# A change to a kernel

A Trainium2 kernel in Tile. Each change is traced through the code before it is run; then its result is given, and at the end why.

## The inputs

From the reference program:

~~~python
D_MODEL = 2048
BATCH = 1
SEQ = 512
DEPTH = 1
GRID_W = 64
CTX_LEN = 256
D_HGRN = 1024
HGRN_HEADS = 8
HGRN_HEAD_DIM = D_HGRN // HGRN_HEADS
CHUNK = 64
D_POOL = 512
POOL_WINDOWS = (2, 4, 8, 16)
POOL_GROUP = D_POOL // len(POOL_WINDOWS)
D_CONV = 512
D_FF = 5632
D_IN = 5 * D_HGRN + D_POOL + 3 * D_CONV
ALPHA = (2 * DEPTH) ** 0.25
BETA = (8 * DEPTH) ** -0.25
EPS = 1e-6
F_MIN = 1e-30
F32 = jnp.float32
kernel_name = 'hybrid_hgrn2_pool_shortconv_dit'
_first_inputs = setup_inputs
_narrow_inputs = setup_inputs
_drawn_inputs = setup_inputs
def setup_inputs(seed: int = 0):
    key = jax.random.key(seed)
    ks = iter(jax.random.split(key, 24))
    def nrm(shape, s):
        return s * jax.random.normal(next(ks), shape, F32)
    D = D_MODEL
    return {
        'x': nrm((BATCH, SEQ, D), 1.0),
        'c': nrm((BATCH, D), 1.0),
        'ctx': nrm((BATCH, CTX_LEN, D), 1.0),
        'c_ctx': nrm((D,), 1.0),
        'w_ada': nrm((DEPTH, D, 6 * D), 0.5 * D ** -0.5),
        'b_ada': nrm((DEPTH, 6 * D), 0.01),
        'w_in': nrm((DEPTH, D, D_IN), D ** -0.5),
        'lb_logits': nrm((2, DEPTH, D_HGRN), 0.5),
        'hgrn_norm_w': 1.0 + nrm((DEPTH, D_HGRN), 0.02),
        'pool_w': nrm((DEPTH, len(POOL_WINDOWS), POOL_GROUP, POOL_GROUP), POOL_GROUP ** -0.5),
        'pool_scale': 1.0 + nrm((DEPTH, D_POOL), 0.1),
        'conv_w': nrm((DEPTH, 3, D_CONV), 3 ** -0.5),
        'w_out': nrm((DEPTH, D, D), BETA * D ** -0.5),
        'ln1_g': 1.0 + nrm((DEPTH, D), 0.02),
        'ln1_b': nrm((DEPTH, D), 0.02),
        'w_up': nrm((DEPTH, D, 2 * D_FF), D ** -0.5),
        'ffn_conv_w': nrm((DEPTH, 3, D_FF), 3 ** -0.5),
        'ffn_conv_b': nrm((DEPTH, D_FF), 0.01),
        'w_down': nrm((DEPTH, D_FF, D), BETA * D_FF ** -0.5),
        'ln2_g': 1.0 + nrm((DEPTH, D), 0.02),
        'ln2_b': nrm((DEPTH, D), 0.02),
    }
def setup_inputs(seed=0):
    import zlib
    import numpy as np
    out = dict(_first_inputs(seed))
    spreads = {}
    factors = {'ctx': 29.852,
     'c_ctx': 8.0,
     'b_ada': 8.0,
     'hgrn_norm_w': 167.369,
     'pool_scale': 30.467,
     'ln1_g': 22.132,
     'ln1_b': 21.603,
     'ffn_conv_b': 200.0,
     'ln2_g': 23.742,
     'ln2_b': 24.108,
     'w_up': 3.088,
     'ffn_conv_w': 3.788,
     'w_down': 3.095}
    for name, (base, spread) in spreads.items():
        noise = np.random.default_rng([zlib.crc32(name.encode()), seed]).standard_normal(out[name].shape)
        drawn = base * np.exp(spread * noise) if base else spread * noise
        out[name] = jnp.asarray(drawn.astype(out[name].dtype))
    for name, factor in factors.items():
        out[name] = (out[name] * factor).astype(out[name].dtype)
    return out
def setup_inputs(seed=0):
    out = dict(_narrow_inputs(seed))
    wider = {'hgrn_norm_w': 3.13, 'pool_scale': 3.13, 'conv_w': 6.85, 'ln2_g': 3.21, 'ln2_b': 3.18}
    for name, times in wider.items():
        mean = out[name].mean()
        out[name] = (mean + times * (out[name] - mean)).astype(out[name].dtype)
    return out
def setup_inputs(seed=0):
    import zlib
    import numpy as np
    out = dict(_drawn_inputs(seed))
    spreads = {}
    factors = {}
    for name, (base, spread) in spreads.items():
        noise = np.random.default_rng([zlib.crc32(name.encode()), seed]).standard_normal(out[name].shape)
        drawn = base * np.exp(spread * noise) if base else spread * noise
        out[name] = jnp.asarray(drawn.astype(out[name].dtype))
    for name, factor in factors.items():
        out[name] = (out[name] * factor).astype(out[name].dtype)
    return out
~~~

## The kernel

This version passes the check below. Parts that the changes do not touch are left out, as marked.

~~~python
from contextlib import ExitStack
import numpy as np
import concourse.bass as bass
import concourse.tile as tile
from concourse import mybir
from concourse.masks import make_identity
F32 = mybir.dt.float32
F32R = mybir.dt.float32r
U8 = mybir.dt.uint8
AF = mybir.ActivationFunctionType
ALU = mybir.AluOpType
PSUM = bass.MemoryType.PSUM
P = 128
D = 2048
KT = D // P
L = 512
LC = 256
NTT = L // P
H = 8
DH = 1024
DFF = 5632
NFF = DFF // P
ALPHA = 2.0 ** 0.25
EPS = 1e-6
F_MIN = 1e-30
LEVELS = (1, 2, 4, 8, 16, 32, 64)
POOL_WINDOWS = (2, 4, 8, 16)
ADA_BLOCKS = (1, 1, 2, 4, 4, 4)
K_BLOCKS = (1, 1, 2, 4, 4, 4)
AHEAD = 600
SPLIT_PAIRS = 3
PORTIONS = (14, 14, 12, 4)
def vw(ap, dims, off=0):
    return bass.AP(tensor=ap.tensor, offset=ap.offset + off,
                   ap=[list(ap.ap[0])] + [list(d) for d in dims])
# ... lines 36 to 55 left out
class Kernel:
    def __init__(self, ctx, tc, I, out):
        self.tc, self.nc, self.I, self.out = tc, tc.nc, I, out
        self.ctx = ctx
        self.persist = ctx.enter_context(tc.tile_pool(name="persist", bufs=1))
        self.ps = ctx.enter_context(tc.tile_pool(name="ps", bufs=1, space=PSUM))
        self.ahead = 0
    def mmbank(self, name, dt=F32):
        return self.ps.tile([P, 512], dt, name=name, tag="mm", bufs=5)
    def glbank(self, name):
        return self.ps.tile([P, 512], F32, name=name, tag="gl", bufs=3)
    def a2(self, name, dt=F32R, n=512):
        return self.persist.tile([P, n], dt, name=name, tag="a2", bufs=34)
    def wload(self, name, src, n, cols, split=True, lo_engine=None):
        nc = self.nc
        with self.tc.high_priority(offset=self.ahead):
            raw = self.persist.tile([P, n, cols], F32, name=f"wr_{name}", tag="wr", bufs=3)
            nc.sync.dma_start(out=raw, in_=src.rearrange("(k p) c -> p k c", p=P))
            if not split:
                return raw
            hi = self.persist.tile([P, n, cols], F32R, name=f"wh_{name}", tag="wh", bufs=2)
            lo = self.persist.tile([P, n, cols], F32R, name=f"wl_{name}", tag="wl", bufs=2)
            nc.scalar.copy(out=hi, in_=raw)
            (lo_engine or nc.vector).tensor_tensor(out=lo, in0=raw, in1=hi.bitcast(F32), op=ALU.subtract)
        return hi, lo
    def mm3(self, out, st, mv, start, stop):
        mm = self.nc.tensor.matmul
        mm(out=out, lhsT=st[0], rhs=mv[0], start=start, stop=False)
        mm(out=out, lhsT=st[0], rhs=mv[1], start=False, stop=False)
        mm(out=out, lhsT=st[1], rhs=mv[0], start=False, stop=stop)
    def rstd(self, pool, var_ap, name, tag, n=1, scale=None):
        nc = self.nc
        t = pool.tile([P, n], F32, name=f"{name}_e", tag=f"{tag}_e", bufs=2)
        if scale is None:
            nc.vector.tensor_scalar(out=t, in0=var_ap, scalar1=EPS, scalar2=None, op0=ALU.add)
        else:
            nc.vector.tensor_scalar(out=t, in0=var_ap, scalar1=scale, scalar2=EPS,
                                    op0=ALU.mult, op1=ALU.add)
        r = pool.tile([P, n], F32, name=f"{name}_r", tag=f"{tag}_r", bufs=2)
        nc.gpsimd.tensor_tensor(out=r, in0=t, in1=self.mhalf[:, 0:n], op=ALU.pow)
        return r
    def affine(self, y, mv, r, g, b):
        nc = self.nc
        nc.vector.scalar_tensor_tensor(out=y, in0=y, scalar=mv[:, 0:1], in1=g, op0=ALU.subtract, op1=ALU.mult)
        nc.vector.scalar_tensor_tensor(out=y, in0=y, scalar=r, in1=b, op0=ALU.mult, op1=ALU.add)
    def setup(self):
        nc, I, pp = self.nc, self.I, self.persist
        self.ident = pp.tile([P, P], F32, name="ident")
        make_identity(nc, self.ident)
        self.ones = pp.tile([P, 32], F32, name="ones")
        nc.vector.memset(self.ones, 1.0)
        self.ones_r = pp.tile([P, P], F32R, name="ones_r")
        nc.scalar.copy(out=self.ones_r, in_=vw(self.ones[:, :], [[0, 4], [1, 32]]))
        self.mhalf = pp.tile([P, 4], F32, name="mhalf")
        nc.vector.memset(self.mhalf, -0.5)
        self.zero = pp.tile([P, 1], F32, name="zero")
        nc.vector.memset(self.zero, 0.0)
        self.cols = {}
    def columns(self, pool, parts, name):
        nc = self.nc
        n = sum(a.shape[0] for _, a in parts)
        rows = pool.tile([n, P], F32, name=f"rows_{name}", tag="rows", bufs=1)
        o = 0
        for _, a in parts:
# ... lines 120 to 123 left out
        col = self.persist.tile([P, n], F32, name=f"col_{name}")
# ... lines 125 to 129 left out
    def setup_columns1(self, pool):
        nc, I, pp = self.nc, self.I, self.persist
# ... lines 132 to 137 left out
        sg = pool.tile([P, 2 * KT], F32, name="sg_c")
        nc.scalar.activation(out=sg, in_=cc, func=AF.Sigmoid)
        self.csil = pp.tile([P, 2 * KT], F32, name="csil")
        nc.vector.tensor_tensor(out=self.csil, in0=cc, in1=sg, op=ALU.mult)
        self.cpad = pool.tile([P, KT, 32], F32, name="cpad")
# ... lines 143 to 145 left out
    def setup_columns2(self, pool):
        nc, I, pp = self.nc, self.I, self.persist
        f = lambda a: a.rearrange("(n p) -> n p", p=P)
        self.sel = pp.tile([P, 8], F32, name="sel")
        nc.sync.dma_start(out=self.sel, in_=I["k_sel"])
        self.columns(pool, [("b_ada", f(I["b_ada"][0])),
                            ("lb", I["lb_logits"].rearrange("a b (n p) -> (a b n) p", p=P)),
                            ("norm_w", f(I["hgrn_norm_w"][0])),
                            ("pool_scale", f(I["pool_scale"][0]))], "a")
    def setup_columns3(self, pool):
        nc, I, pp = self.nc, self.I, self.persist
        f = lambda a: a.rearrange("(n p) -> n p", p=P)
        self.masks = pp.tile([P, 7, P], U8, name="masks")
        mf = pool.tile([P, 7, P], F32, name="masks_f", tag="xn", bufs=2)
# ... lines 160 to 164 left out
        e = pp.tile([P, 2 * H], F32, name="lb_e")
        mx = pool.tile([P, 2 * H], F32, name="lb_mx")
# ... lines 167 to 169 left out
        s = pool.tile([P, 2 * H], F32, name="lb_s")
        nc.vector.tensor_copy(out=s, in_=e)
        nc.vector.reciprocal(out=s, in_=s)
        pr = pool.tile([P, 2 * H], F32, name="lb_p")
        nc.vector.tensor_tensor(out=pr, in0=e, in1=s, op=ALU.mult)
        self.lb = pp.tile([P, 2 * H], F32, name="lb_lo")
        nc.vector.tensor_tensor(out=self.lb, in0=pr, in1=pr, op=ALU.subtract)
        self.oml = pp.tile([P, 2 * H], F32, name="lb_oml")
        nc.vector.tensor_scalar(out=self.oml, in0=self.lb, scalar1=-1.0, scalar2=1.0,
                                op0=ALU.mult, op1=ALU.add)
    def norm_in(self, src, tiles, rp, name):
        nc = self.nc
        for t, chunks in enumerate(tiles):
            st = rp.tile([P, 4, 6], F32, name=f"st_{name}{t}", tag="st", bufs=2)
            for q, xs in enumerate(chunks):
                nc.vector.bn_stats(out=st[:, q], in_=xs)
            mv = rp.tile([P, 2], F32, name=f"mv_{name}{t}", tag="mv", bufs=2)
            nc.vector.bn_aggr(out=mv, in_=st)
            r = self.rstd(rp, mv[:, 1:2], f"ln_{name}{t}", "ln")
            nmr = rp.tile([P, 1], F32, name=f"nmr_{name}{t}", tag="nmr", bufs=2)
# ... lines 190 to 196 left out
    def load_in(self, xp, rp):
        nc = self.nc
        last = xp.tile([P, NTT, 512], F32, name="x_last", tag="s0", bufs=1)
        self.xn = []
        for t in range(NTT):
            chunks = []
            for j in range(4):
                c = self.a2(f"xn_{t}_{j}", F32) if j < 3 else last[:, t]
                nc.sync.dma_start(out=c, in_=self.I["x"][0, t * P:(t + 1) * P, 512 * j:512 * j + 512])
                chunks.append(c)
            self.xn.append(chunks)
    def load_ctx(self, rp):
        nc = self.nc
        self.cn = []
        for t in range(LC // P):
            chunks = []
            for j in range(4):
                c = (self.a2(f"cn_{t}_{j}", F32) if j < 2 else
                     rp.tile([P, 512], F32, name=f"cn_{t}_{j}", tag="hc", bufs=18))
                nc.sync.dma_start(out=c, in_=self.I["ctx"][0, t * P:(t + 1) * P, 512 * j:512 * j + 512])
                chunks.append(c)
            self.cn.append(chunks)
    def ada_first(self, rp, k0, n):
# ... lines 220 to 223 left out
        for q in range(KT // kp):
            pieces = []
            for s in range(2):
                if n == 1:
                    raw = self.a2(f"ada_{k0}_{q}_{s}", F32).rearrange("p (k c) -> p k c", k=kp)
                else:
                    pool, tag = ((self.xp, "k"), (rp, "xn"))[s]
                    raw = pool.tile([P, kp, nf], F32, name=f"ada_{k0}_{q}_{s}", tag=tag, bufs=2)
# ... lines 232 to 240 left out
        sb = rp.tile([P, nf], F32, name=f"adas_{k0}", tag="adas", bufs=1)
# ... lines 242 to 253 left out
    def modulate1(self, xp, rp, k0, n):
        nc = self.nc
        m = lambda k, i: self.mods1[:, 4 * k + i:4 * k + i + 1]
        tmp = xp.tile([P, n, L], F32, name=f"tx_{k0}", tag="v", bufs=2)
# ... lines 258 to 269 left out
        tmp = rp.tile([P, n, LC], F32, name=f"tc_{k0}", tag="tc", bufs=1)
# ... lines 271 to 278 left out
        h = rp.tile([P, n, LC], F32R, name=f"hch_{k0}", tag="hc", bufs=18)
        l = rp.tile([P, n, LC], F32R, name=f"hcl_{k0}", tag="hc", bufs=18)
        nc.scalar.copy(out=h, in_=tmp)
        nc.gpsimd.tensor_tensor(out=l, in0=tmp, in1=h.bitcast(F32), op=ALU.subtract)
        for e in range(n):
            self.hch.append(h[:, e])
            self.hcl.append(l[:, e])
    def proj_T(self, banks, wt, kts, hi, lo, first, last, shared=False):
        wh, wl = wt
        for j, k in enumerate(kts):
            for h in range(2):
                self.mm3(banks[h], (wh[:, j, h * P:(h + 1) * P], wl[:, j, h * P:(h + 1) * P]),
                         (hi[k], lo[k]),
                         start=(first and j == 0 and (h == 0 or not shared)),
                         stop=(last and j == len(kts) - 1 and (h == 1 or not shared)))
    def proj_N(self, banks, wt, kts, hi, lo, ntt, first, last):
        wh, wl = wt
        for j, k in enumerate(kts):
            for t in range(ntt):
                tk = slice(t * P, (t + 1) * P)
                self.mm3(banks[t // 2][:, (t % 2) * 256:(t % 2) * 256 + 256],
                         (hi[k][:, tk], lo[k][:, tk]), (wh[:, j, :], wl[:, j, :]),
                         start=(first and j == 0 and t % 2 == 0),
                         stop=(last and j == len(kts) - 1 and t % 2 == 1))
    def ramp(self, xp, rp):
        nc, w = self.nc, self.I["w_in"][0]
        self.mods1 = rp.tile([P, KT * 4], F32, name="mods1")
# ... lines 306 to 310 left out
        T0 = [xp.tile([P, 2, L], F32, name=f"T_{h}", tag="t", bufs=2) for h in range(2)]
        V0 = xp.tile([P, NTT, 256], F32, name="v_0", tag="v", bufs=2)
        accC = [[rp.tile([P, 512], F32, name=f"accC_{d}_{p}") for p in range(4)] for d in range(2)]
        accV = [rp.tile([P, 512], F32, name=f"accV_{p}") for p in range(4)]
        def put(dst, src, first):
            if first:
                nc.scalar.copy(out=dst, in_=src)
            else:
                nc.vector.tensor_tensor(out=dst, in0=src, in1=dst, op=ALU.add)
# ... lines 320 to 322 left out
        def advance(k_end):
            while ada and ada[0][0] < k_end:
                b = ada.pop(0)
                if b[0] > 0:
                    self.ada_first(rp, *b)
                for k in range(b[0], b[0] + b[1], 2):
                    self.modulate1(xp, rp, k, min(2, b[1]))
        k0 = 0
        for kb, nk in enumerate(K_BLOCKS):
# ... lines 332 to 338 left out
            for ty in range(3):
                for p in range(4):
                    c0 = DH * (1 + ty) + 256 * p
                    wt = self.wload(f"r_{kb}_{ty}_{p}", w[k0 * P:(k0 + nk) * P, c0:c0 + 256], nk, 256)
                    if ty == 0:
                        if p == 0:
                            b = [self.mmbank(f"rv_{kb}_{i}") for i in range(2)]
                            self.proj_N(b, wt, kts, self.hxh, self.hxl, NTT, True, True)
                            for i in range(2):
                                put(V0[:, 2 * i:2 * i + 2].rearrange("p a b -> p (a b)"), b[i], first)
                        b = self.mmbank(f"rcv_{kb}_{p}")
                        self.proj_N([b], wt, kts, self.hch, self.hcl, LC // P, True, True)
                        put(accV[p], b, first)
                    else:
                        d = ty - 1
                        if p == 0:
                            b = [self.mmbank(f"rx_{kb}_{d}_{i}") for i in range(2)]
                            self.proj_T(b, wt, kts, self.hxh, self.hxl, True, True)
                            for i in range(2):
                                put(T0[i][:, 1 - d], b[i], first)
                        b = self.mmbank(f"rc_{kb}_{d}_{p}")
                        self.proj_T([b[:, 0:LC], b[:, LC:512]], wt, kts, self.hch, self.hcl, True, True, shared=True)
                        put(accC[d][p], b, first)
            k0 += nk
        self.S0 = xp.tile([P, 2, H, P], F32, name="S0", tag="s0", bufs=1)
        for p in range(4):
            kc = [None, None]
            for d in range(2):
                z = accC[d][p]
                kp = rp.tile([P, 2, 512], F32, name=f"ckp_{d}_{p}", tag="xn", bufs=2)
# ... lines 369 to 371 left out
                for h in range(2):
# ... lines 373 to 376 left out
                    if d == 0:
# ... lines 378 to 381 left out
                        nc.vector.tensor_tensor(out=ks, in0=ks, in1=pr[:, h * LC + 1:(h + 1) * LC], op=ALU.mult)
                    else:
                        nc.vector.tensor_tensor_scan(
                            out=pr[:, h * LC:h * LC + LC - 1], data0=z[:, h * LC:h * LC + LC - 1],
# ... lines 386 to 389 left out
                for i in range(4):
                    nc.tensor.transpose(out=pt[:, i * P:(i + 1) * P], in_=k[:, i * P:(i + 1) * P], identity=self.ident)
                nc.scalar.copy(out=z, in_=pt)
                pst = self.glbank(f"cst_{d}_{p}")
                for h in range(2):
                    for i in range(2):
                        nc.tensor.matmul(out=pst[:, h * P:(h + 1) * P], lhsT=z[:, (2 * h + i) * P:(2 * h + i + 1) * P],
                                         rhs=accV[p][:, i * 256 + h * P:i * 256 + (h + 1) * P],
                                         start=(i == 0), stop=(i == 1))
                nc.scalar.copy(out=self.S0[:, d, 2 * p:2 * p + 2].rearrange("p a b -> p (a b)"), in_=pst[:, 0:256])
        return T0, V0
    def gate_f(self, s, col):
        nc = self.nc
        nc.vector.tensor_scalar(out=s, in0=s, scalar1=self.oml[:, col:col + 1], scalar2=self.lb[:, col:col + 1],
                                op0=ALU.mult, op1=ALU.add)
        nc.vector.tensor_scalar(out=s, in0=s, scalar1=F_MIN, scalar2=None, op0=ALU.max)
    def gate_k(self, s, col):
        self.nc.scalar.activation(out=s, in_=s, func=AF.Copy, scale=self.oml[:, col:col + 1])
    def gates(self, zsrc, T, K, d, col):
        nc = self.nc
        nc.scalar.activation(out=K[:, d], in_=zsrc, func=AF.Sigmoid, scale=-1.0)
        nc.scalar.activation(out=T[:, 1 - d], in_=zsrc, func=AF.Sigmoid)
        self.gate_f(T[:, 1 - d], col)
        self.gate_k(K[:, d], col)
    def proj_x(self, name, c0, natural=False):
        w = self.I["w_in"][0]
        b = [self.mmbank(f"px_{name}_{i}") for i in range(2)]
        for q in range(4):
            wt = self.wload(f"x_{name}_{q}", w[512 * q:512 * q + 512, c0:c0 + 256], 4, 256)
            self.background()
            kts = list(range(4 * q, 4 * q + 4))
            if natural:
                self.proj_N(b, wt, kts, self.hxh, self.hxl, NTT, q == 0, q == 3)
            else:
                self.proj_T(b, wt, kts, self.hxh, self.hxl, q == 0, q == 3)
        return b
    def heads(self, xp, gp, T0, V0):
        nc = self.nc
        for p in range(4):
            qs, Qs, gs = [], [], []
            b = self.proj_x(f"q{p}", 256 * p)
            for h in range(2):
                sg = gp.tile([P, L], F32, name=f"sq_{p}_{h}", tag="sig", bufs=1)
                nc.scalar.activation(out=sg, in_=b[h], func=AF.Sigmoid)
                q = gp.tile([P, L], F32, name=f"q_{p}_{h}", tag="q", bufs=2)
                nc.vector.tensor_tensor(out=q, in0=b[h], in1=sg, op=ALU.mult)
                qs.append(q)
            if p == 0:
                T, V = T0, V0
            else:
                V = xp.tile([P, NTT, 256], F32, name=f"v_{p}", tag="v", bufs=2)
                b = self.proj_x(f"v{p}", DH + 256 * p, natural=True)
                for i in range(2):
                    nc.scalar.copy(out=V[:, 2 * i:2 * i + 2].rearrange("p a b -> p (a b)"), in_=b[i])
            b = self.proj_x(f"g{p}", 4 * DH + 256 * p)
            for h in range(2):
                g = gp.tile([P, L], F32, name=f"g_{p}_{h}", tag="gs", bufs=2)
                nc.scalar.activation(out=g, in_=b[h], func=AF.Sigmoid)
                nc.vector.tensor_tensor(out=g, in0=b[h], in1=g, op=ALU.mult)
                gs.append(g)
            if p > 0:
                T = [xp.tile([P, 2, L], F32, name=f"T_{2 * p + h}", tag="t", bufs=2) for h in range(2)]
            K = [xp.tile([P, 2, L], F32, name=f"K_{2 * p + h}", tag="k", bufs=2) for h in range(2)]
# ... lines 453 to 458 left out
            for h in range(2):
                Q = gp.tile([P, 2, L], F32, name=f"Q_{p}_{h}", tag="Q", bufs=2)
                nc.vector.tensor_tensor(out=Q, in0=vw(qs[h][:, :], [[0, 2], [1, L]]), in1=T[h], op=ALU.mult)
                Qs.append(Q)
            steps = [self.gla(gp, 2 * p + h, qs[h], Qs[h], K[h], T[h], V[:, :, h * P:(h + 1) * P], gs[h])
                     for h in range(2)]
# ... lines 465 to 469 left out
    def gla(self, gp, hd, q, Q, K, T, V, gs):
        nc = self.nc
        A = gp.tile([P, L], F32, name=f"A_{hd}", tag="A", bufs=2)
        A3 = A.rearrange("p (c t) -> p c t", c=4)
        Qa, Ka = Q[:, :, :], K[:, :, :]
        T2 = gp.tile([P, 2, L // 2], F32, name=f"T2_{hd}", tag="T2", bufs=2)
        cur, ts_, oth, tso = T[:, :, :], L, T2[:, :, :], L // 2
        n = L
        for li, m in enumerate(LEVELS):
            nb = L // (2 * m)
            kc = gp.tile([P, L], F32, name=f"kc_{hd}_{m}", tag="kc", bufs=2)
# ... lines 481 to 483 left out
            for c in range(4):
                nc.tensor.matmul(out=pl[:, c * P:(c + 1) * P], lhsT=kc[:, c * P:(c + 1) * P],
                                 rhs=vw(Qa, [[2 * m, 64 // m], [L + m, 2], [1, m]], c * P), start=True, stop=True)
            if li == 0:
                nc.scalar.copy(out=A, in_=pl)
                kd = gp.tile([P, L], F32, name=f"kd_{hd}", tag="kc", bufs=2)
                nc.gpsimd.tensor_tensor(out=kd, in0=K[:, 0], in1=K[:, 1], op=ALU.add)
                pd = self.glbank(f"dg_{hd}")
                for c in range(4):
                    nc.tensor.matmul(out=pd[:, c * P:(c + 1) * P], lhsT=kd[:, c * P:(c + 1) * P],
                                     rhs=q[:, c * P:(c + 1) * P], start=True, stop=True)
                self.put_masked(A3, pd, 0)
            else:
                self.put_masked(A3, pl, li)
            qv = vw(Qa, [[2 * m, nb], [L + m, 2], [1, m]])
            nc.vector.tensor_tensor(out=qv, in0=qv, in1=vw(cur, [[2, nb], [ts_ - 1, 2], [0, m]], 1), op=ALU.mult)
            kf = vw(Ka, [[2 * m, nb], [1, m]])
            kb = vw(Ka, [[2 * m, nb], [1, m]], L + m)
            nc.gpsimd.tensor_tensor(out=kf, in0=kf, in1=vw(cur, [[2, nb], [0, m]], ts_ + 1), op=ALU.mult)
            nc.gpsimd.tensor_tensor(out=kb, in0=kb, in1=vw(cur, [[2, nb], [0, m]]), op=ALU.mult)
            nc.vector.tensor_tensor(out=vw(oth, [[tso, 2], [1, nb]]), in0=vw(cur, [[ts_, 2], [2, nb]]),
                                    in1=vw(cur, [[ts_, 2], [2, nb]], 1), op=ALU.mult)
            cur, ts_, oth, tso = oth, tso, cur, ts_
            yield
        kT = gp.tile([P, 2, 3, P], F32, name=f"kT_{hd}", tag="kT", bufs=1)
        S = gp.tile([P, 2, 3, P], F32, name=f"S_{hd}", tag="S", bufs=1)
        states = [[None] * 4, [None] * 4]
        for d in range(2):
            pk = self.glbank(f"kTp_{hd}_{d}")
            for i in range(3):
                nc.tensor.transpose(out=pk[:, i * P:(i + 1) * P], in_=K[:, d, (i + d) * P:(i + d + 1) * P],
                                    identity=self.ident)
            nc.scalar.copy(out=kT[:, d].rearrange("p a b -> p (a b)"), in_=pk[:, 0:3 * P])
            pu = self.glbank(f"U_{hd}_{d}")
            for i in range(3):
                nc.tensor.matmul(out=pu[:, i * P:(i + 1) * P], lhsT=kT[:, d, i], rhs=V[:, i + d], start=True, stop=True)
            order = (0, 1, 2) if d == 0 else (2, 1, 0)
            prev = self.S0[:, d, hd]
            states[d][0 if d == 0 else 3] = prev
            for i in order:
                c = i + d
                nc.vector.scalar_tensor_tensor(out=S[:, d, i], in0=prev, scalar=vw(cur, [[1, 1]], (1 - d) * ts_ + c),
                                               in1=pu[:, i * P:(i + 1) * P], op0=ALU.mult, op1=ALU.add)
                prev = S[:, d, i]
                states[d][c + 1 if d == 0 else c - 1] = prev
        po = self.glbank(f"o_{hd}")
        for c in range(4):
            tk = slice(c * P, (c + 1) * P)
            nc.tensor.matmul(out=po[:, tk], lhsT=A[:, tk], rhs=V[:, c], start=True, stop=False)
            nc.tensor.matmul(out=po[:, tk], lhsT=Q[:, 1, tk], rhs=states[0][c], start=False, stop=False)
            nc.tensor.matmul(out=po[:, tk], lhsT=Q[:, 0, tk], rhs=states[1][c], start=False, stop=True)
        ss = gp.tile([P, 4], F32, name=f"ss_{hd}", tag="ss", bufs=2)
        sq = gp.tile([P, P], F32, name=f"sqr_{hd}", tag="sqr", bufs=1)
# ... lines 537 to 539 left out
        on = gp.tile([P, L], F32, name=f"on_{hd}", tag="sig", bufs=1)
        for c in range(4):
            nc.vector.tensor_scalar(out=on[:, c * P:(c + 1) * P], in0=po[:, c * P:(c + 1) * P],
                                    scalar1=r[:, c:c + 1], scalar2=None, op0=ALU.mult)
        pt = self.glbank(f"oT_{hd}")
        for c in range(4):
            nc.tensor.transpose(out=pt[:, c * P:(c + 1) * P], in_=on[:, c * P:(c + 1) * P], identity=self.ident)
        o = gp.tile([P, L], F32, name=f"ot_{hd}", tag="o", bufs=16)
        nc.vector.scalar_tensor_tensor(out=o, in0=pt, scalar=self.cols["norm_w"][:, hd:hd + 1], in1=gs,
                                       op0=ALU.mult, op1=ALU.mult)
        self.o[hd] = o
    def put_masked(self, A3, pl, i):
        self.nc.vector.copy_predicated(out=A3, mask=vw(self.masks[:, i], [[0, 4], [1, P]]),
                                       data=pl.rearrange("p (c t) -> p c t", c=4))
    def background(self):
        self.bg_due += 2.8
        while self.bg_due >= 1.0:
            self.bg_due -= 1.0
            next(self.bg, None)
    def ada_rest(self, gp):
        nc, w = self.nc, self.I["w_ada"][0]
        for g in range(16):
            acc = gp.tile([P, 512], F32, name=f"aacc_{g}", tag="aacc", bufs=1)
            c0 = 2 * D + 512 * g
            for k in range(KT):
                raw = gp.tile([P, 512], F32, name=f"a2_{g}_{k}", tag="wa", bufs=2)
                nc.sync.dma_start(out=raw, in_=w[k * P:(k + 1) * P, c0:c0 + 512])
                if k == 0:
                    nc.vector.tensor_scalar(out=acc, in0=raw, scalar1=self.csil[:, 0:1], scalar2=None, op0=ALU.mult)
                else:
                    nc.vector.scalar_tensor_tensor(out=acc, in0=raw, scalar=self.csil[:, k:k + 1], in1=acc,
                                                   op0=ALU.mult, op1=ALU.add)
                if k < KT - 1:
                    yield
            pr = self.glbank(f"a2r_{g}")
            for i in range(4):
                nc.tensor.matmul(out=pr[32 * i:32 * i + 32, 0:P], lhsT=self.ones,
                                 rhs=acc[:, i * P:(i + 1) * P], start=True, stop=True)
            rs = gp.tile([P, P], F32, name=f"a2s_{g}", tag="sqr", bufs=1)
            nc.scalar.copy(out=rs, in_=pr[:, 0:P])
            pc = self.glbank(f"a2c_{g}")
            nc.tensor.matmul(out=pc[:, 0:4], lhsT=rs, rhs=self.sel[:, 4:8], start=True, stop=True)
            dst = self.mods2[:, 4 * g:4 * g + 4]
            bc = self.cols["b_ada"][:, 2 * KT + 4 * g:2 * KT + 4 * g + 4]
            if g // 4 == 2:
                nc.vector.scalar_tensor_tensor(out=dst, in0=pc[:, 0:4], scalar=1.0, in1=bc, op0=ALU.add, op1=ALU.add)
            else:
                nc.vector.tensor_tensor(out=dst, in0=pc[:, 0:4], in1=bc, op=ALU.add)
            yield
    def row_chunk(self, pool, name, base, j, tag, scratch):
        nc = self.nc
        dg = scratch(f"dg_{name}_{j}")
        for i in range(4):
            nc.vector.tensor_scalar(out=dg[:, i * P:(i + 1) * P], in0=self.ident,
                                    scalar1=self.mods2[:, base + 4 * j + i:base + 4 * j + i + 1], scalar2=None,
                                    op0=ALU.mult)
        dh, dl = self.a2(f"dh_{name}_{j}"), self.a2(f"dl_{name}_{j}")
        nc.scalar.copy(out=dh, in_=dg)
        nc.vector.tensor_tensor(out=dl, in0=dg, in1=dh.bitcast(F32), op=ALU.subtract)
        pb = self.glbank(f"row_{name}_{j}")
        nc.tensor.matmul(out=pb, lhsT=self.ones_r, rhs=dh, start=True, stop=False)
        nc.tensor.matmul(out=pb, lhsT=self.ones_r, rhs=dl, start=False, stop=True)
        t = pool.tile([P, 512], F32, name=f"rowt_{name}_{j}", tag=tag[0], bufs=tag[1])
        nc.scalar.copy(out=t, in_=pb)
        return t
    def local(self, gp):
        nc, I = self.nc, self.I
        pw = gp.tile([P, 4, P], F32, name="pool_w", tag="q", bufs=2)
        nc.sync.dma_start(out=pw, in_=I["pool_w"][0].rearrange("g p q -> p g q"))
        inv = gp.tile([P, 4, 64], F32, name="inv", tag="sig", bufs=1)
        nc.sync.dma_start(out=inv, in_=I["k_inv"])
        R = L // 64
        for p in range(2):
            b = self.proj_x(f"pool{p}", 5 * DH + 256 * p)
            for i in range(2):
                g = 2 * p + i
                win = POOL_WINDOWS[g]
                W = 64 + win
                pad = gp.tile([P, R, W], F32, name=f"pad_{g}", tag="Q", bufs=2)
                nc.gpsimd.memset(pad, 0.0)
                nc.vector.tensor_copy(out=pad[:, :, win // 2:win // 2 + 64],
                                      in_=b[i].rearrange("p (r t) -> p r t", t=64))
                src, s = pad, 1
                tmp = gp.tile([P, R, W], F32, name=f"win_{g}", tag="Q", bufs=2)
# ... lines 624 to 631 left out
                dd = gp.tile([P, R, 64], F32, name=f"pd_{g}", tag="gs", bufs=2)
                nc.vector.tensor_tensor(out=dd, in0=sums[:, :, 0:64], in1=vw(inv[:, g], [[0, R], [1, 64]]), op=ALU.mult)
                nc.vector.tensor_tensor(out=dd, in0=dd, in1=pad[:, :, win // 2:win // 2 + 64], op=ALU.subtract)
                py = self.glbank(f"py_{g}")
                nc.tensor.matmul(out=py, lhsT=pw[:, g], rhs=dd.rearrange("p r t -> p (r t)"), start=True, stop=True)
                o = gp.tile([P, L], F32, name=f"op_{g}", tag="o", bufs=16)
                nc.scalar.activation(out=o, in_=py, func=AF.Copy, scale=self.cols["pool_scale"][:, g:g + 1])
                self.o[H + g] = o
        cw = self.cols["conv_w"]
        base = 5 * DH + 512
        for p in range(2):
            b = self.proj_x(f"cg{p}", base + 512 + 256 * p)
            cg = []
            for i in range(2):
                t = gp.tile([P, L], F32, name=f"cg_{p}_{i}", tag="A", bufs=2)
                nc.scalar.copy(out=t, in_=b[i])
                cg.append(t)
            b = self.proj_x(f"ch{p}", base + 1024 + 256 * p)
            ys = []
            for i in range(2):
                n = 2 * p + i
                nc.vector.tensor_tensor(out=cg[i], in0=b[i], in1=cg[i], op=ALU.mult)
                y = gp.tile([P, L], F32, name=f"cy_{p}_{i}", tag="o", bufs=16)
# ... lines 655 to 659 left out
                nc.vector.scalar_tensor_tensor(out=y3[:, :, 0:63], in0=c3[:, :, 1:64], scalar=cw[:, 8 + n:9 + n],
                                               in1=y3[:, :, 0:63], op0=ALU.mult, op1=ALU.add)
                ys.append(y)
            b = self.proj_x(f"cb{p}", base + 256 * p)
            for i in range(2):
                nc.vector.tensor_tensor(out=ys[i], in0=b[i], in1=ys[i], op=ALU.mult)
                self.o[H + 4 + 2 * p + i] = ys[i]
    def split_o(self):
        nc = self.nc
        self.oh, self.ol = [], []
        for k in range(KT):
            h, l = self.a2(f"oh_{k}"), self.a2(f"ol_{k}")
            nc.scalar.copy(out=h, in_=self.o[k])
            nc.vector.tensor_tensor(out=l, in0=self.o[k], in1=h.bitcast(F32), op=ALU.subtract)
            self.oh.append(h)
            self.ol.append(l)
    def out_half(self, cp, hf):
        nc, w = self.nc, self.I["w_out"][0]
        x = self.I["x"][0]
        tts = (2 * hf, 2 * hf + 1)
        stats = {}
        for t in tts:
            self.y[t] = cp.tile([P, 4, 512], F32, name=f"y_{t}", tag="y", bufs=4)
            nc.sync.dma_start(out=self.y[t], in_=x[t * P:(t + 1) * P].rearrange("p (c j) -> p c j", j=512))
            stats[t] = cp.tile([P, 4, 6], F32, name=f"st1_{t}", tag="st", bufs=4)
        for j in range(4):
            g1 = self.row_chunk(cp, f"g1_{hf}", 0, j, ("rb", 1), lambda n: cp.tile([P, 512], F32, name=n, tag="rc", bufs=2))
            b = [self.mmbank(f"wo_{hf}_{j}_{i}") for i in range(2)]
            for q in range(8):
                wt = self.wload(f"wo_{hf}_{j}_{q}", w[256 * q:256 * q + 256, 512 * j:512 * j + 512], 2, 512)
                for jj in range(2):
                    k = 2 * q + jj
                    for i, t in enumerate(tts):
                        tk = slice(t * P, (t + 1) * P)
                        self.mm3(b[i], (self.oh[k][:, tk], self.ol[k][:, tk]), (wt[0][:, jj], wt[1][:, jj]),
                                 start=(k == 0), stop=(k == KT - 1))
            for i, t in enumerate(tts):
                tmp = cp.tile([P, 512], F32, name=f"wt_{hf}_{j}_{i}", tag="rc", bufs=2)
                nc.vector.tensor_tensor(out=tmp, in0=b[i], in1=g1, op=ALU.mult)
                yc = self.y[t][:, j]
                nc.vector.scalar_tensor_tensor(out=yc, in0=yc, scalar=ALPHA, in1=tmp, op0=ALU.mult, op1=ALU.add)
                nc.vector.bn_stats(out=stats[t][:, j], in_=yc)
        return stats
    def norm_mid(self, cp, hf, stats):
        nc, I = self.nc, self.I
        tts = (2 * hf, 2 * hf + 1)
        mvs, st2 = {}, {}
        for t in tts:
            mv = cp.tile([P, 2], F32, name=f"mv1_{t}", tag="mv", bufs=4)
            nc.vector.bn_aggr(out=mv, in_=stats[t])
            mvs[t] = (mv, self.rstd(cp, mv[:, 1:2], f"ln1_{t}", "ln"))
            st2[t] = cp.tile([P, 4, 6], F32, name=f"st2_{t}", tag="st", bufs=4)
        for j in range(4):
            rows = []
            for nm in ("ln1_g", "ln1_b"):
                rt = cp.tile([P, 512], F32, name=f"{nm}_{hf}_{j}", tag="ra", bufs=2)
                src = I[nm][0:1, 512 * j:512 * j + 512]
                nc.sync.dma_start(out=rt, in_=src.broadcast_to((P, 512)))
                rows.append(rt)
            for t in tts:
                yc = self.y[t][:, j]
# ... lines 721 to 723 left out
        for t in tts:
            mv = cp.tile([P, 2], F32, name=f"mv2_{t}", tag="mv", bufs=4)
            nc.vector.bn_aggr(out=mv, in_=st2[t])
            mvs[t] = (mv, self.rstd(cp, mv[:, 1:2], f"ln2_{t}", "ln"))
        for j in range(4):
            xns = []
            for t in tts:
                mv, r = mvs[t]
                xn = cp.tile([P, 512], F32, name=f"xn2_{t}_{j}", tag="rc", bufs=2)
                nc.vector.tensor_scalar(out=xn, in0=self.y[t][:, j], scalar1=mv[:, 0:1], scalar2=r,
                                        op0=ALU.subtract, op1=ALU.mult)
                xns.append(xn)
            for kk in range(2):
                pt = self.glbank(f"x2T_{hf}_{j}_{kk}")
                for e in range(2):
                    for i in range(2):
                        nc.tensor.transpose(out=pt[:, e * 256 + i * P:e * 256 + (i + 1) * P],
                                            in_=xns[i][:, (2 * kk + e) * P:(2 * kk + e + 1) * P], identity=self.ident)
                k2 = 2 * j + kk
                tmp = self.a2(f"m2_{hf}_{k2}", F32)
                for e in range(2):
                    k = 2 * k2 + e
                    nc.scalar.activation(out=tmp[:, e * 256:(e + 1) * 256], in_=pt[:, e * 256:(e + 1) * 256],
                                         func=AF.Identity, scale=self.mods2[:, 2 * KT + k:2 * KT + k + 1],
                                         bias=self.mods2[:, KT + k:KT + k + 1])
                if hf == 0:
                    self.h2h.append(cp.tile([P, 2, L], F32R, name=f"h2h_{k2}", tag="hx2", bufs=16))
                    self.h2l.append(cp.tile([P, 2, L], F32R, name=f"h2l_{k2}", tag="hx2", bufs=16))
                tk = slice(hf * 256, hf * 256 + 256)
                t3 = tmp.rearrange("p (e t) -> p e t", e=2)
                hh = self.h2h[k2][:, :, tk]
                nc.scalar.copy(out=hh, in_=t3)
                nc.vector.tensor_tensor(out=self.h2l[k2][:, :, tk], in0=t3, in1=hh.bitcast(F32), op=ALU.subtract)
    def up(self, p, t0, n):
        nc, w = self.nc, self.I["w_up"][0]
        tags = ("mm", "mm", "mm", "gl") if self.upc % 2 == 0 else ("mm", "mm", "gl", "gl")
        self.upc += 1
        nb = {"mm": 5, "gl": 3}
        banks = [self.ps.tile([P, 512], F32, name=f"up_{p}_{t0}_{i}", tag=tags[i], bufs=nb[tags[i]]) for i in range(4)]
        tk = slice(t0, t0 + n)
        for s in (1, 0):
            for q in range(4):
                wh, wl = self.wload(f"up_{p}_{t0}_{s}_{q}",
                                    w[512 * q:512 * q + 512, s * DFF + 256 * p:s * DFF + 256 * p + 256], 4, 256)
                for j in range(4):
                    k = 4 * q + j
                    mv = (self.h2h[k // 2][:, k % 2, tk], self.h2l[k // 2][:, k % 2, tk])
                    for i in range(2):
                        self.mm3(banks[2 * s + i][:, 0:n], (wh[:, j, i * P:(i + 1) * P], wl[:, j, i * P:(i + 1) * P]),
                                 mv, start=(k == 0), stop=(k == KT - 1))
        for i in range(2):
            f = 2 * p + i
            u, g = banks[i][:, 0:n], banks[2 + i][:, 0:n]
            c = self.a2(f"cv_{f}_{t0}", F32)[:, 0:n]
            s = self.a2(f"cs_{f}_{t0}", F32)[:, 0:n]
            col = lambda nm: self.cols[nm][:, f:f + 1]
            nc.scalar.activation(out=c, in_=g, func=AF.Identity, scale=col("ffn_w1"), bias=col("ffn_b"))
            g3 = g.rearrange("p (r t) -> p r t", t=64)
            c3 = c.rearrange("p (r t) -> p r t", t=64)
            nc.vector.scalar_tensor_tensor(out=c3[:, :, 1:64], in0=g3[:, :, 0:63], scalar=col("ffn_w0"),
                                           in1=c3[:, :, 1:64], op0=ALU.mult, op1=ALU.add)
            nc.vector.scalar_tensor_tensor(out=c3[:, :, 0:63], in0=g3[:, :, 1:64], scalar=col("ffn_w2"),
                                           in1=c3[:, :, 0:63], op0=ALU.mult, op1=ALU.add)
            nc.scalar.activation(out=s, in_=c, func=AF.Sigmoid)
            nc.gpsimd.tensor_tensor(out=s, in0=c, in1=s, op=ALU.mult)
            nc.vector.tensor_tensor(out=c, in0=u, in1=s, op=ALU.mult)
            if f not in self.h:
                self.h[f] = (self.a2(f"hh_{f}"), self.a2(f"hl_{f}"))
            hh, hl = self.h[f][0][:, tk], self.h[f][1][:, tk]
            nc.scalar.copy(out=hh, in_=c)
            nc.gpsimd.tensor_tensor(out=hl, in0=c, in1=hh.bitcast(F32), op=ALU.subtract)
    def acc_y(self, cp, t, j, bank, first, adder=None):
        nc = self.nc
        tmp = self.a2(f"yt_{t}_{j}", F32)
        nc.vector.tensor_tensor(out=tmp, in0=bank, in1=self.g2[j], op=ALU.mult)
        yc = self.y[t][:, j]
        if first:
            nc.vector.scalar_tensor_tensor(out=yc, in0=yc, scalar=ALPHA, in1=tmp, op0=ALU.mult, op1=ALU.add)
        else:
            (adder or nc.vector).tensor_tensor(out=yc, in0=yc, in1=tmp, op=ALU.add)
    def down(self, cp, f0, n, first):
        w = self.I["w_down"][0]
        for j in range(4):
            tags = ("mm", "mm", "mm", "gl") if self.upc % 2 == 0 else ("mm", "mm", "gl", "gl")
            self.upc += 1
            nb = {"mm": 5, "gl": 3}
            banks = [self.ps.tile([P, 512], F32, name=f"dn_{f0}_{j}_{i}", tag=tags[i], bufs=nb[tags[i]]) for i in range(4)]
            for q in range(n // 2):
                r0 = (f0 + 2 * q) * P
                wt = self.wload(f"dn_{f0}_{j}_{q}", w[r0:r0 + 256, 512 * j:512 * j + 512], 2, 512)
                for jj in range(2):
                    f = f0 + 2 * q + jj
                    for t in range(NTT):
                        tk = slice(t * P, (t + 1) * P)
                        self.mm3(banks[t], (self.h[f][0][:, tk], self.h[f][1][:, tk]), (wt[0][:, jj], wt[1][:, jj]),
                                 start=(f == f0), stop=(f == f0 + n - 1))
            for t in range(NTT):
                self.acc_y(cp, t, j, banks[t], first)
    def resident(self, cp, f0, n):
        nc, w = self.nc, self.I["w_down"][0]
        self.res = {}
        for f in range(f0, f0 + n):
            for j2 in range(2):
                raw = self.wload(f"rs_{f}_{j2}", w[f * P:(f + 1) * P, 1024 * j2:1024 * j2 + 1024], 1, 1024, split=False)
                for e in range(2):
                    j = 2 * j2 + e
                    t = cp.tile([P, 2, 512], F32R, name=f"res_{f}_{j}", tag="hx2", bufs=16)
                    rv = raw[:, 0, e * 512:(e + 1) * 512]
                    nc.scalar.copy(out=t[:, 0], in_=rv)
                    nc.vector.tensor_tensor(out=t[:, 1], in0=rv, in1=t[:, 0].bitcast(F32), op=ALU.subtract)
                    self.res[f, j] = t
    def finish(self, cp, f0, n):
        nc, I = self.nc, self.I
        rows = {}
        for nm in ("ln2_g", "ln2_b"):
            for j in range(4):
                rt = self.a2(f"{nm}_{j}", F32)
                nc.vector.tensor_copy(out=rt[0:1, 0:1], in_=self.h[NFF - 1][1][0:1, 0:1].bitcast(F32))
                nc.sync.dma_start(out=rt, in_=I[nm][0:1, 512 * j:512 * j + 512].broadcast_to((P, 512)))
                rows[nm, j] = rt
        for t in range(NTT):
            tk = slice(t * P, (t + 1) * P)
            st = cp.tile([P, 4, 6], F32, name=f"st3_{t}", tag="st", bufs=4)
            for j in range(4):
                bank = self.mmbank(f"fin_{t}_{j}")
                for f in range(f0, f0 + n):
                    r = self.res[f, j]
                    self.mm3(bank, (self.h[f][0][:, tk], self.h[f][1][:, tk]), (r[:, 0], r[:, 1]),
                             start=(f == f0), stop=(f == f0 + n - 1))
                self.acc_y(cp, t, j, bank, False, nc.gpsimd if j < 2 else None)
                nc.vector.bn_stats(out=st[:, j], in_=self.y[t][:, j])
            mv = cp.tile([P, 2], F32, name=f"mv3_{t}", tag="mv", bufs=4)
            nc.vector.bn_aggr(out=mv, in_=st)
            r = self.rstd(cp, mv[:, 1:2], f"ln3_{t}", "ln")
            nmr = cp.tile([P, 1], F32, name=f"nmr_{t}", tag="nmr", bufs=2)
            nc.vector.tensor_scalar(out=nmr, in0=mv[:, 0:1], scalar1=r, scalar2=-1.0, op0=ALU.mult, op1=ALU.mult)
            pooled = (3, 2) if t < NTT - 1 else (3,)
            for j in (3, 0, 2, 1):
                yc = self.y[t][:, j]
                if j in pooled:
                    nc.scalar.activation(out=yc, in_=yc, func=AF.Identity, scale=r, bias=nmr)
                    nc.gpsimd.tensor_tensor(out=yc, in0=yc, in1=rows["ln2_g", j], op=ALU.mult)
                    nc.gpsimd.tensor_tensor(out=yc, in0=yc, in1=rows["ln2_b", j], op=ALU.add)
                else:
                    self.affine(yc, mv, r, rows["ln2_g", j], rows["ln2_b", j])
                nc.sync.dma_start(out=self.out[0, t * P:(t + 1) * P, 512 * j:512 * j + 512], in_=yc)
    def run(self):
        tc, nc = self.tc, self.nc
        self.setup()
        self.mods2 = self.persist.tile([P, 4 * KT], F32, name="mods2")
        self.o = [None] * KT
        with tc.tile_pool(name="xp", bufs=1) as xp:
            self.xp = xp
            with tc.tile_pool(name="rp", bufs=1) as rp:
# ... lines 878 to 881 left out
            with tc.tile_pool(name="gp", bufs=1) as gp:
# ... lines 883 to 888 left out
        with tc.tile_pool(name="cp", bufs=1) as cp:
            self.y, self.h2h, self.h2l, self.h = {}, [], [], {}
            self.upc = 0
            st0 = self.out_half(cp, 0)
            self.norm_mid(cp, 0, st0)
            st1 = self.out_half(cp, 1)
            for p in range(SPLIT_PAIRS):
                self.up(p, 0, 256)
            self.norm_mid(cp, 1, st1)
            for p in range(SPLIT_PAIRS):
                self.up(p, 256, 256)
            f0 = 0
            bounds = []
            for n in PORTIONS:
                bounds.append((f0, n))
                f0 += n
            pair = SPLIT_PAIRS
            for i, (f0, n) in enumerate(bounds[:-1]):
                end = bounds[-1][0] + bounds[-1][1] if i == len(bounds) - 2 else f0 + n
                while 2 * pair < end:
                    self.up(pair, 0, L)
                    pair += 1
                if i == 0:
                    g2tags = (("ra", 2), ("ra", 2), ("rb", 1), ("rc", 2))
                    self.g2 = [self.row_chunk(cp, "g2", 3 * KT, j, g2tags[j],
                                              lambda n_: self.a2(n_, F32))
                               for j in range(4)]
                self.down(cp, f0, n, i == 0)
            self.resident(cp, *bounds[-1])
            self.finish(cp, *bounds[-1])
_INS = ['x', 'c', 'ctx', 'c_ctx', 'w_ada', 'b_ada', 'w_in', 'lb_logits', 'hgrn_norm_w', 'pool_w',
        'pool_scale', 'conv_w', 'w_out', 'ln1_g', 'ln1_b', 'w_up', 'ffn_conv_w', 'ffn_conv_b',
        'w_down', 'ln2_g', 'ln2_b']
def build(tc, aps, out):
    with ExitStack() as ctx:
        Kernel(ctx, tc, aps, out).run()
def kernel(**inputs):
    import concourse.bacc as bacc
    from concourse.bass_utils import run_bass_kernel_spmd
    nc = bacc.Bacc("TRN2", target_bir_lowering=False, num_devices=1)
    arrays, aps = {}, {}
    host = {n: np.ascontiguousarray(inputs[n]) for n in _INS}
    host.update(host_constants())
    for name, a in host.items():
        arrays[f"in_{name}_dram"] = a
        aps[name] = nc.dram_tensor(f"in_{name}_dram", a.shape, mybir.dt.from_np(a.dtype), kind="ExternalInput").ap()
    out = nc.dram_tensor("out_0_dram", (1, L, D), F32, kind="ExternalOutput").ap()
    with tile.TileContext(nc) as tc:
        build(tc, aps, out)
    r = run_bass_kernel_spmd(nc, [arrays], core_ids=[0])
    return r.results[0]["out_0_dram"]
~~~

## The check

Each version is built for the chip and then run in the instruction-level simulator with its race detector on. The run must end, and the outputs must be finite and agree with the reference within bounds. A version can fail by a data race, a semaphore race, a deadlock, NaN or inf, wrong values, a read of memory that it has not written, or a refusal by the build. The simulator fills memory that was never written with NaN and refuses most reads of bytes that still belong to an earlier tile. Tile gives a tile its slot at its first write; tiles of one tag take their slots in the order in which the code first writes them, while other ready work may be reordered; a deadlock over slots is found when the kernel is built. The race detector takes semaphore waits and drains, with what follows from them, as order. Queue order serves between TensorE's matmuls and transposes, except in the row-tile case below; on another engine it does not order a compute instruction's write after an earlier compute instruction's read, whatever the distance. It also counts as data races, when nothing orders them, two engines on one PSUM bank and 32-partition quadrant, reads included; two matmuls from different row tiles of one tiling mode into one bank and quadrant; and two Pool instructions in which different Q7 cores both read or both write the same 16 partitions, the cores being counted from each operand's start partition. A wait on an engine's compute instruction covers its earlier compute instructions. Most reads of SBUF or PSUM bytes last written under another tensor's name are refused, padding included.

## Change 1, to the kernel above

~~~diff
--- before.py
+++ after.py
@@ -586,19 +586,21 @@
             else:
                 nc.vector.tensor_tensor(out=dst, in0=pc[:, 0:4], in1=bc, op=ALU.add)
             yield
-    def row_chunk(self, pool, name, base, j, tag, scratch):
-        nc = self.nc
-        dg = scratch(f"dg_{name}_{j}")
+    def row_prepare(self, name, base, j):
+        nc = self.nc
+        dg, dh, dl = self.a2(f"dg_{name}_{j}", F32), self.a2(f"dh_{name}_{j}"), self.a2(f"dl_{name}_{j}")
         for i in range(4):
             nc.vector.tensor_scalar(out=dg[:, i * P:(i + 1) * P], in0=self.ident,
                                     scalar1=self.mods2[:, base + 4 * j + i:base + 4 * j + i + 1], scalar2=None,
                                     op0=ALU.mult)
-        dh, dl = self.a2(f"dh_{name}_{j}"), self.a2(f"dl_{name}_{j}")
         nc.scalar.copy(out=dh, in_=dg)
         nc.vector.tensor_tensor(out=dl, in0=dg, in1=dh.bitcast(F32), op=ALU.subtract)
+        return dh, dl
+    def row_chunk(self, pool, name, j, parts, tag):
+        nc = self.nc
         pb = self.glbank(f"row_{name}_{j}")
-        nc.tensor.matmul(out=pb, lhsT=self.ones_r, rhs=dh, start=True, stop=False)
-        nc.tensor.matmul(out=pb, lhsT=self.ones_r, rhs=dl, start=False, stop=True)
+        nc.tensor.matmul(out=pb, lhsT=self.ones_r, rhs=parts[0], start=True, stop=False)
+        nc.tensor.matmul(out=pb, lhsT=self.ones_r, rhs=parts[1], start=False, stop=True)
         t = pool.tile([P, 512], F32, name=f"rowt_{name}_{j}", tag=tag[0], bufs=tag[1])
         nc.scalar.copy(out=t, in_=pb)
         return t
@@ -683,7 +685,7 @@
             nc.sync.dma_start(out=self.y[t], in_=x[t * P:(t + 1) * P].rearrange("p (c j) -> p c j", j=512))
             stats[t] = cp.tile([P, 4, 6], F32, name=f"st1_{t}", tag="st", bufs=4)
         for j in range(4):
-            g1 = self.row_chunk(cp, f"g1_{hf}", 0, j, ("rb", 1), lambda n: cp.tile([P, 512], F32, name=n, tag="rc", bufs=2))
+            parts = self.row_prepare(f"g1_{hf}", 0, j)
             b = [self.mmbank(f"wo_{hf}_{j}_{i}") for i in range(2)]
             for q in range(8):
                 wt = self.wload(f"wo_{hf}_{j}_{q}", w[256 * q:256 * q + 256, 512 * j:512 * j + 512], 2, 512)
@@ -693,6 +695,7 @@
                         tk = slice(t * P, (t + 1) * P)
                         self.mm3(b[i], (self.oh[k][:, tk], self.ol[k][:, tk]), (wt[0][:, jj], wt[1][:, jj]),
                                  start=(k == 0), stop=(k == KT - 1))
+            g1 = self.row_chunk(cp, f"g1_{hf}", j, parts, ("rb", 1))
             for i, t in enumerate(tts):
                 tmp = cp.tile([P, 512], F32, name=f"wt_{hf}_{j}_{i}", tag="rc", bufs=2)
                 nc.vector.tensor_tensor(out=tmp, in0=b[i], in1=g1, op=ALU.mult)
@@ -850,7 +853,7 @@
                     r = self.res[f, j]
                     self.mm3(bank, (self.h[f][0][:, tk], self.h[f][1][:, tk]), (r[:, 0], r[:, 1]),
                              start=(f == f0), stop=(f == f0 + n - 1))
-                self.acc_y(cp, t, j, bank, False, nc.gpsimd if j < 2 else None)
+                self.acc_y(cp, t, j, bank, False, nc.gpsimd if j < 2 and t < NTT - 1 else None)
                 nc.vector.bn_stats(out=st[:, j], in_=self.y[t][:, j])
             mv = cp.tile([P, 2], F32, name=f"mv3_{t}", tag="mv", bufs=4)
             nc.vector.bn_aggr(out=mv, in_=st)
@@ -903,16 +906,17 @@
                 bounds.append((f0, n))
                 f0 += n
             pair = SPLIT_PAIRS
+            self.g2 = []
+            g2tags = (("ra", 2), ("ra", 2), ("rb", 1), ("rc", 2))
             for i, (f0, n) in enumerate(bounds[:-1]):
                 end = bounds[-1][0] + bounds[-1][1] if i == len(bounds) - 2 else f0 + n
                 while 2 * pair < end:
+                    parts = self.row_prepare("g2", 3 * KT, len(self.g2)) if len(self.g2) < 4 else None
                     self.up(pair, 0, L)
+                    if parts:
+                        j = len(self.g2)
+                        self.g2.append(self.row_chunk(cp, "g2", j, parts, g2tags[j]))
                     pair += 1
-                if i == 0:
-                    g2tags = (("ra", 2), ("ra", 2), ("rb", 1), ("rc", 2))
-                    self.g2 = [self.row_chunk(cp, "g2", 3 * KT, j, g2tags[j],
-                                              lambda n_: self.a2(n_, F32))
-                               for j in range(4)]
                 self.down(cp, f0, n, i == 0)
             self.resident(cp, *bounds[-1])
             self.finish(cp, *bounds[-1])
~~~

### Trace

1. Hunks in order.
 - `row_chunk` is split. `row_prepare` writes `dg`, `dh`, `dl`, all now from `self.a2` (persist pool, tag "a2", `bufs=34`, [P, 512] four-byte elements). The `scratch` argument is gone.
 - The new `row_chunk` takes a "gl" bank, runs two matmuls over `parts` with `ones_r`, and copies into `t` under `tag[0]`.
 - `out_half`: `row_prepare(f"g1_{hf}", 0, j)` stands before the projection and `row_chunk` after its 8 weight blocks. `dg` moves from cp tag "rc" (2 slots) to "a2".
 - `finish`: the adder for j < 2 becomes Vector at t = 3.
 - `run`: the g2 rows are prepared before `self.up(pair, 0, L)` and broadcast after it, for the first four pairs. The old list built before `down` is gone.

2. Values of the split row. `dg` block i is `ident` scaled by column `base + 4 * j + i`; `dh` is its F32R copy and `dl` the remainder. The two matmuls with `start=True` then `start=False, stop=True` add both parts in one "gl" bank. The arithmetic is that of the old function. For g2, `base` is 3 * KT = 48 and j runs 0..3, so columns 48..63 of the 64 in `mods2`: in range. Closed by `self.mods2 = self.persist.tile([P, 4 * KT], ...)`.

3. Operand legality. `dg` as F32 in SBUF is written by Vector tensor_scalar, read by ScalarE copy and by Vector subtract. `rhs=parts[0]` and `parts[1]` are F32R with an F32R `lhsT`. The output is 512 fp32 columns, one whole bank, which is the limit the Trainium skill's PSUM page gives for a matmul output. Nothing illegal.

4. Question: does "a2" have room for a third tile per row chunk in `out_half`? Who holds the tag there must be counted.
 - `split_o` runs `for k in range(KT)` with `h, l = self.a2(f"oh_{k}"), self.a2(f"ol_{k}")`. KT = 16, so 32 tiles, all first written in code ahead of `out_half`, which reads `self.oh` and `self.ol`. The call itself is in the left-out part of `run`, but `split_o` is the only printed writer of these lists and `out_half` indexes them for k = 0..15.
 - Their last readers are the matmuls `(self.oh[k][:, tk], self.ol[k][:, tk])`. With hf = 0, `tts` is (0, 1); with hf = 1 it is (2, 3). Every k is read in each j of each half, so each of the 32 tiles has its last reader in hf = 1, j = 3.
 - Slots left: 34 - 32 = 2, once every earlier tenant is released.

5. First trip, hf = 0, j = 0, slots by hand.
 - `dg_g1_0_0` first written by the four `nc.vector.tensor_scalar`: slot 33.
 - `dh_g1_0_0` first written by `nc.scalar.copy(out=dh, in_=dg)`: slot 34.
 - `dl_g1_0_0` first written by `nc.vector.tensor_tensor(out=dl, in0=dg, in1=dh.bitcast(F32), op=ALU.subtract)`: a 35th slot is needed.
 In the old code `dg` was `cp.tile([P, 512], F32, name=n, tag="rc", bufs=2)`, so `dh` and `dl` filled exactly slots 33 and 34. The count matches the constant 34 of the version that passes.

6. Question: can any of the 34 be released before `dl` is written?
 - `dg`: its last reader is the very subtract that writes `dl`. Its release waits on that instruction, which waits for a slot. A tile's release depends on all its accessors, so an instruction's output cannot take its own input's slot.
 - `dh`: read by the same subtract, and by the `rhs=parts[0]` matmul. Same circle.
 - `oh_k`, `ol_k`: each needs the matmuls of hf = 1, j = 3 to have run. Suppose the matmuls run ahead of `row_chunk`. Each j takes two "mm" banks of five. Banks return only after `nc.vector.tensor_tensor(out=tmp, in0=b[i], in1=g1, op=ALU.mult)`, which needs `g1`, which comes from `pb`, whose second matmul reads `dl`. At j = 0 and 1 four banks are filled; j = 2 needs two more and only one is left. The eight groups of the two halves can never reach the last one.
 - Further, j = 1's own `dg` is an "a2" tile that comes after `dl` in the tag order, so nothing later in the tag helps either.
 So no release is possible and `dl_g1_0_0` waits for ever.

7. Could reordering avoid it? Tiles of one tag are first written in code order, so `dl` follows all of `oh`/`ol` and both `dg` and `dh`. Delaying `oh` tiles past `dl` is therefore not available. Earlier tenants of the tag hold at most other slots and only make matters worse. The circle holds on every schedule.

8. The g2 hunk, briefly. At pair 3, `self.h` already holds f = 0..5, that is 12 "a2" tiles; `row_prepare` adds three and `up` adds `cv`, `cs`, `hh`, `hl`. At pair 6, f = 0..11 gives 24 held, plus 3, plus four for the first f. Pairs 3..6 serve the four rows and are all inside `while 2 * pair < end` with `end` = 14 at i = 0. So `self.g2` has length 4 before the first `down`, and `acc_y` finds `self.g2[j]` for every j. At pair 6: 24 + dg, dh, dl = 27, and the pair's own 4 kept tiles plus two or more temporaries reach 33; `dg` is released after `dl`. This fits.

9. The g2 targets: "ra" twice, "rb", "rc". Their former tenants in `norm_mid` and `out_half` are finished by then, and `norm_mid(cp, 1, st1)` precedes. "rb" holds g1 of hf = 1, j = 3, whose readers are in `out_half`. No circle there.

10. PSUM: `up` takes "gl" banks and the new `row_chunk` takes one after it; three "gl" slots rotate, each freed by its evacuation. In `out_half`, `b` holds two "mm" banks while `pb` takes "gl". Closed by `tag="gl", bufs=3` being separate from `tag="mm"`.

11. `finish`: at t = 3, `(adder or nc.vector).tensor_tensor(out=yc, in0=yc, in1=tmp, ...)` on SBUF operands followed by `bn_stats` on Vector; Tile orders them through the accesses. The values are unchanged.

12. Weighing. The arithmetic, banks and the g2 list stand. One fault is certain: 32 live `oh`/`ol` tiles plus `dg`, `dh`, `dl` make 35 in a tag of 34 slots at the first `row_prepare` of `out_half`, and every release depends on `dl`. A cycle over slots is found while the kernel is built, ahead of any run. The forecast is a deadlock.

Verdict before the run: it deadlocks (chance of passing: 3 in 100).

### Result

The version deadlocked.

~~~text
DeadlockException: Deadlock detected!
Tile dl_g1_0_0_9215 (needed by I-9221, InstTensorTensor from kernel.py::597) is waiting for a slot of tag 'a2' of pool 'persist' (bufs=34); all of that tag's slots are held by dg_g1_0_0_9213, dh_g1_0_0_9214, oh_0_9138, oh_10_9178, oh_11_9182, oh_12_9186, oh_13_9190, oh_14_9194, oh_15_9198, oh_1_9142, oh_2_9146, oh_3_9150, oh_4_9154, oh_5_9158, oh_6_9162, oh_7_9166, oh_8_9170, oh_9_9174, ol_0_9139, ol_10_9179, ol_11_9183, ol_12_9187, ol_13_9191, ol_14_9195, ol_15_9199, ol_1_9143, ol_2_9147, ol_3_9151, ol_4_9155, ol_5_9159, ol_6_9163, ol_7_9167, ol_8_9171, ol_9_9175.
Tile ln1_g_0_1_9909 (needed by I-9910, InstDMACopy from kernel.py::720) is waiting for a slot of tag 'ra' of pool 'cp' (bufs=2); all of that tag's slots are held by ln1_b_0_0_9901, ln1_g_0_0_9899.
Tile wo_0_2_1_9559 (needed by I-9569, InstMatmult from kernel.py::83) is waiting for a slot of tag 'mm' of pool 'ps' (bufs=5); all of that tag's slots are held by wo_0_0_0_9222, wo_0_0_1_9223, wo_0_1_0_9390, wo_0_1_1_9391, wo_0_2_0_9558.
Tile wh_wo_0_2_2_9598 (needed by I-9600, InstTensorCopy from kernel.py::78) is waiting for a slot of tag 'wh' of pool 'persist' (bufs=2); all of that tag's slots are held by wh_wo_0_2_0_9562, wh_wo_0_2_1_9580.
Tile wr_wo_0_2_5_9650 (needed by I-9651, InstDMACopy from kernel.py::73) is waiting for a slot of tag 'wr' of pool 'persist' (bufs=3); all of that tag's slots are held by wr_wo_0_2_2_9596, wr_wo_0_2_3_9614, wr_wo_0_2_4_9632.
If the tiles on a line above must be live at the same time, raise bufs= for their tag or give some of them another tag.
  line 940, in kernel: with tile.TileContext(nc) as tc:
~~~

## Trying a fix

Steps 4 to 6 found this fault: the 'a2' line, with dl_g1_0_0_9215 waiting, lists step 5's 34 holders. The trigger is dg moving into "a2"; returning only out_half's dg to "rc" restores the space without undoing the split.

~~~diff
--- before.py
+++ after.py
@@ -587,7 +587,7 @@
                 nc.vector.tensor_tensor(out=dst, in0=pc[:, 0:4], in1=bc, op=ALU.add)
             yield
-    def row_prepare(self, name, base, j):
-        nc = self.nc
-        dg, dh, dl = self.a2(f"dg_{name}_{j}", F32), self.a2(f"dh_{name}_{j}"), self.a2(f"dl_{name}_{j}")
+    def row_prepare(self, name, base, j, scratch):
+        nc = self.nc
+        dg, dh, dl = scratch(f"dg_{name}_{j}"), self.a2(f"dh_{name}_{j}"), self.a2(f"dl_{name}_{j}")
         for i in range(4):
             nc.vector.tensor_scalar(out=dg[:, i * P:(i + 1) * P], in0=self.ident,
@@ -686,5 +686,5 @@
             stats[t] = cp.tile([P, 4, 6], F32, name=f"st1_{t}", tag="st", bufs=4)
         for j in range(4):
-            parts = self.row_prepare(f"g1_{hf}", 0, j)
+            parts = self.row_prepare(f"g1_{hf}", 0, j, lambda n: cp.tile([P, 512], F32, name=n, tag="rc", bufs=2))
             b = [self.mmbank(f"wo_{hf}_{j}_{i}") for i in range(2)]
             for q in range(8):
@@ -912,5 +912,5 @@
                 end = bounds[-1][0] + bounds[-1][1] if i == len(bounds) - 2 else f0 + n
                 while 2 * pair < end:
-                    parts = self.row_prepare("g2", 3 * KT, len(self.g2)) if len(self.g2) < 4 else None
+                    parts = self.row_prepare("g2", 3 * KT, len(self.g2), lambda n_: self.a2(n_, F32)) if len(self.g2) < 4 else None
                     self.up(pair, 0, L)
                     if parts:
~~~

In out_half "a2" then holds 32 + dh + dl = 34. In "rc" each dg is released after its subtract, leaving two slots for the wt tiles, and the next dg follows their releases. The g2 scratch stays in "a2", where pair 6 holds 24 before its three row tiles, so it fits. The remaining risk is a slot cycle through the later row_chunk, but its "gl" bank and "rb" slot are freed by earlier rows. Chance of passing: 91 in 100.

The patched version passed the check.

The run confirms the slot count: the patched version builds and passes. It was not run on a chip. The patch cures the fault. It gives up `dg`'s own place in "a2" in `out_half`: the next row's `dg` now shares two "rc" slots with the `wt` tiles and waits until one is released, as in the original kernel. The message also offers a larger `bufs=` for "a2"; no run tried that, and whether SBUF has room for one more slot cannot be told from the printed lines. No run tested the g2 or `finish` hunks alone.

## Why change 1 failed

Tile releases a slot only after all accessors of its tile, so an instruction that needs a new slot cannot take that of a tile it reads. That holds `dg` and `dh`. The `oh` and `ol` tiles stay held because their last matmuls, in the second half, wait through the "mm" banks and `g1` for `dl`. Before the change `dg` in `out_half` came from the "rc" tag of `cp`, outside "a2". The original row therefore asked "a2" only for `dh` and `dl`, which was what the live `oh` and `ol` tiles left.

On a chip. The build stops while the instructions are being ordered, so no program exists and nothing reaches a chip.

The trace in hindsight. The forecast was right, and steps 4 to 6 decided it. Step 4 rested on a left-out call of `split_o`; the message settles it by naming `oh_0` to `oh_15` and `ol_0` to `ol_15`. The g2 steps, 8 and 9, and the `finish` step, 11, are consistent with the patched version, which keeps those changes and passes, although no run tested them alone.

To carry over. When a change moves a scratch tile into a shared slot tag, add up the tiles live there for as long as it is held, including long-lived ones whose last readers come later. If they exceed the slots, check whether the release of every holder waits, directly or through other instructions, on the instruction that needs one more slot.
